# Hybrid encoder layer: neighbourhood, latent and cross attention, gated feed-forward network

A Trainium2 kernel in Tile, and a series of changes to it. Each change is traced through the code, then its result is given.

The kernel streams 496 weight pieces through `wt.piece()`, splits each into a high and a low part, and multiplies them on TensorE against activations split the same way. Softmax, normalisation, transposes and residual additions run as generators in `bg`: each `yield` gives a count, and `bg.tick` inside the matmul loops runs a generator's next step when its count reaches zero or below, so the counts fix where those instructions stand in the code. The pieces lie in `_weights` in the order in which the calls consume them. Slots come from tagged pools, among them four one-bank PSUM tiles under `a` and two two-bank tiles under `pm`. Tile orders reads after earlier writes, and `ordered` keeps the marked instructions in program order.

## The inputs

The reference program's inputs, by name, type and shape:

~~~text
x: float32 [1, 256, 2048]
mem: float32 [1, 256, 2048]
ln_mix: float32 [1, 2048]
w_in: float32 [1, 2048, 3904]
q_norm: float32 [1, 512]
kv_norm: float32 [1, 256]
w_uq: float32 [1, 512, 1536]
w_ukv: float32 [1, 256, 2048]
na_rpb: float32 [1, 8, 15, 31]
na_out_norm: float32 [1, 1024]
mla_out_norm: float32 [1, 1024]
w_out: float32 [1, 2048, 2048]
ln_mem: float32 [1, 2048]
mem_norm: float32 [1, 2048]
w_xq: float32 [1, 2048, 2048]
w_xk: float32 [1, 2048, 2048]
w_xv: float32 [1, 2048, 2048]
w_xo: float32 [1, 2048, 2048]
ln_ffn: float32 [1, 2048]
w_gate: float32 [1, 2048, 5632]
w_up: float32 [1, 2048, 5632]
w_down: float32 [1, 5632, 2048]
final_norm: float32 [2048]
~~~

## The kernel

This version passes the check below.

~~~python
import math
from contextlib import ExitStack
import numpy as np
import concourse.bass as bass
import concourse.tile as tile
from concourse import mybir
from concourse.masks import make_identity
from concourse._compat import with_exitstack
F32 = mybir.dt.float32
F32R = mybir.dt.float32r
BF16 = mybir.dt.bfloat16
AF = mybir.ActivationFunctionType
OP = mybir.AluOpType
AX = mybir.AxisListType
PSUM = bass.MemoryType.PSUM
P = 128
DM = 2048
KB = DM // P
T = 256
TT = T // P
EPS = 1e-6
GW, GR, NCOL = 64, 4, 16
NAH, MLH, XH = 8, 8, 4
RANK_Q, RANK_KV, ROPE = 512, 256, 64
FF = 5632
FHALF = (24, 20)
RPB = 15 * 31
MASKED, BIG = -1e30, 3e38
PE_EL = 1024
CW = 512
KVR = RANK_KV + ROPE
EARLY = KB
N_PIECE = 496
N_RAW = (N_PIECE + 1) // 2
RAWS = 3
SPLITS = 3
HELD = 4
G_MIX, G_MEM, G_XQ, G_FFN, G_Q, G_KV, G_NA, G_ML = 0, 16, 32, 48, 64, 68, 70, 78
N_GAIN = 86
W_EV = 3
W_TR = 5
W_QK, W_EXP, W_PT, W_PV = 6, 2, 8, 6
W_HEADS = 8
W_ROPE = 9
W_BIAS0, W_BIAS = 8, 10
N_WARM = 11
@with_exitstack
def tile_hybrid_encoder(ctx, tc, x, xt, mem, memt, gains, fgain, rope, rpb, weights, out):
    nc = tc.nc
    const = ctx.enter_context(tc.tile_pool(name="const", bufs=1))
    wp = ctx.enter_context(tc.tile_pool(name="wp", bufs=1))
    xsp = ctx.enter_context(tc.tile_pool(name="xsp", bufs=1))
    res = ctx.enter_context(tc.tile_pool(name="res", bufs=1))
    scr = ctx.enter_context(tc.tile_pool(name="scr", bufs=2))
    dram = ctx.enter_context(tc.tile_pool(name="dram", bufs=1, space=bass.MemoryType.DRAM))
    psm = ctx.enter_context(tc.tile_pool(name="psm", bufs=2, space=PSUM))
    psa = ctx.enter_context(tc.tile_pool(name="psa", bufs=4, space=PSUM))
    ordered = tc.keep_in_program_order
    xs = xsp.tile([P, KB, 2, T], F32R, name="xs", tag="xsA")
    xr = res.tile([P, TT, DM], F32, name="xr")
    gain = const.tile([P, N_GAIN], F32, name="gain")
    nc.scalar.dma_start(gain, gains)
    rp = const.tile([P, 2, TT, ROPE], F32, name="rp")
    cos_t, sin_t = rp[:, 0], rp[:, 1]
    xf = {}
    def load_x(j, queue):
        xf[j] = scr.tile([P, 2, T], F32, name="xf", tag=("ev", "gate")[j % 2])
        queue.dma_start(xf[j], x[:, 2 * j:2 * j + 2, :])
    load_x(0, nc.scalar)
    ones = const.tile([P, P], F32, name="ones")
    nc.vector.memset(ones, 1.0)
    neghalf = const.tile([P, TT], F32, name="neghalf")
    nc.vector.memset(neghalf, -0.5)
    ident = const.tile([P, P], F32, name="ident")
    make_identity(nc, ident)
    keep = const.tile([P, GW], F32, name="keep")
    nc.gpsimd.memset(keep, BIG)
    for rr in range(P // GW):
        v = keep[rr * GW:(rr + 1) * GW]
        nc.gpsimd.affine_select(out=v[:, 0:48], in_=v[:, 0:48], pattern=[[1, 48]], base=8, channel_multiplier=-1,
                                compare_op=OP.is_ge, fill=MASKED)
        nc.gpsimd.affine_select(out=v[:, 16:64], in_=v[:, 16:64], pattern=[[-1, 48]], base=-9, channel_multiplier=1,
                                compare_op=OP.is_ge, fill=MASKED)
    ready = const.tile([P, TT], F32, name="ready")
    nc.scalar.activation(ready, neghalf, AF.Copy)
    def split(dst_hi, dst_lo, src, scale=None):
        if scale is None:
            ordered(nc.scalar.activation(dst_hi, src, AF.Copy))
            ordered(nc.vector.tensor_sub(dst_lo, src, dst_hi.bitcast(F32)))
        else:
            ordered(nc.scalar.activation(dst_hi, src, AF.Copy, scale=scale))
            ordered(nc.vector.scalar_tensor_tensor(dst_lo, src, scale, dst_hi.bitcast(F32),
                                           op0=OP.mult, op1=OP.subtract))
    class Weights:
        def __init__(self):
            self.taken = self.done = self.loaded = 0
            self.raw, self.parts = {}, {}
        def load(self, upto):
            while self.loaded < min(upto, N_RAW):
                r = self.loaded
                self.loaded += 1
                self.raw[r] = wp.tile([P, 2 * PE_EL], F32, name="raw", tag="raw", bufs=RAWS)
                if r:
                    n = min(2, N_PIECE - 2 * r) * PE_EL
                    nc.sync.dma_start(self.raw[r][:, :n], weights[r, :, :n])
        def split(self):
            p = self.done
            self.done += 1
            r, j = divmod(p, 2)
            cuts = (0, PE_EL // 2, PE_EL) if p == 0 else (0, PE_EL)
            cuts = [slice(j * PE_EL + a, j * PE_EL + b) for a, b in zip(cuts, cuts[1:])]
            self.load(r + (1 if p < 2 else 1 + j if p < EARLY else RAWS))
            raw = self.raw[r]
            if p < 2:
                for c in cuts:
                    nc.sync.dma_start(raw[:, c], weights[r, :, c])
            if p >= N_PIECE - HELD:
                hi, lo = (self.held[:, p - N_PIECE + HELD, i] for i in range(2))
            else:
                hi = wp.tile([P, PE_EL], F32R, name="whi", tag="whi", bufs=SPLITS)
                lo = wp.tile([P, PE_EL], F32R, name="wlo", tag="wlo", bufs=SPLITS)
            for c in cuts:
                d = slice(c.start - j * PE_EL, c.stop - j * PE_EL)
                split(hi[:, d], lo[:, d], raw[:, c])
            self.parts[p] = hi, lo
        def piece(self):
            ahead = 0 if self.taken < 2 else 1 if self.taken < EARLY else SPLITS - 1
            while self.done <= min(self.taken + ahead, N_PIECE - 1):
                self.split()
            self.taken += 1
            return self.parts.pop(self.taken - 1)
    wt = Weights()
    class Background:
        def __init__(self):
            self.jobs = []
        def add(self, job):
            wait = next(job, None)
            if wait is not None:
                self.jobs.append([wait, job])
        def tick(self, n=1):
            for j in list(self.jobs):
                j[0] -= n
                while j[0] <= 0:
                    wait = next(j[1], None)
                    if wait is None:
                        self.jobs.remove(j)
                        break
                    j[0] = wait
    bg = Background()
    def mm_block(ps, whi, wlo, a, first, last):
        rhs = a.rearrange("p s t -> p (s t)")
        if last and not first:
            ordered(nc.tensor.matmul(ps[:, 0:T], wlo, a[:, 0, :], start=False, stop=False))
            ordered(nc.tensor.matmul(ps, whi, rhs, start=False, stop=True))
        else:
            ordered(nc.tensor.matmul(ps, whi, rhs, start=first, stop=False))
            ordered(nc.tensor.matmul(ps[:, 0:T], wlo, a[:, 0, :], start=False, stop=last))
    def mm_split(ps, a, b, first, last):
        for i, (u, v) in enumerate(((0, 0), (0, 1), (1, 0))):
            ordered(nc.tensor.matmul(ps, a[:, u, :], b[:, v, :], start=first and i == 0, stop=last and i == 2))
    def block(a, k):
        if isinstance(a, list):
            a, k = a[k]
        return a[:, k]
    def linear_fm(a, nk):
        pm = psm.tile([P, 2, 2 * T], F32, name="pm", tag="pm")
        for k in range(nk):
            if k % 4 == 0:
                hi, lo = wt.piece()
            for f in range(2):
                s = slice(k % 4 * T + f * P, k % 4 * T + (f + 1) * P)
                mm_block(pm[:, f, :], hi[:, s], lo[:, s], block(a, k), k == 0, k == nk - 1)
            bg.tick()
        return pm
    def products(o, ak, t, hi, lo, first, last):
        ts_ = slice(t * P, (t + 1) * P)
        ordered(nc.tensor.matmul(o, ak[:, 0, ts_], hi, start=first, stop=False))
        ordered(nc.tensor.matmul(o, ak[:, 0, ts_], lo, start=False, stop=False))
        ordered(nc.tensor.matmul(o, ak[:, 1, ts_], hi, start=False, stop=last))
    def linear(a, nk, pm=None, ks=None, cw=CW, ready=None):
        if pm is None:
            pm = psm.tile([P, TT, CW], F32, name="pm", tag="pm")
        per = PE_EL // cw
        for k in ks or range(nk):
            assert ready is None or ready() > k
            if k % per == 0:
                hi, lo = wt.piece()
            s = slice(k % per * cw, (k % per + 1) * cw)
            ak = block(a, k)
            for t in range(TT):
                o = (pm[t] if isinstance(pm, list) else pm[:, t])[:, 0:cw]
                products(o, ak, t, hi[:, s], lo[:, s], k == 0, k == nk - 1)
            bg.tick(2 if cw == CW else 1)
        return pm
    def combine(pm):
        t = scr.tile([P, 2, T], F32, name="cmt", tag="sq")
        ordered(nc.scalar.activation(t, pm[:, :, T:2 * T], AF.Copy))
        dst = scr.tile([P, 2, T], F32, name="cmu", tag="pr", bufs=3)
        ordered(nc.vector.tensor_add(dst, pm[:, :, 0:T], t))
        return dst
    def sumsq(dst, src, scale=1.0):
        junk = scr.tile([P, CW], F32, name="junk", tag="sq")
        ordered(nc.scalar.activation(junk[:, :src.shape[-1]], src, AF.Square, scale=scale, accum_out=dst))
    def square_into(acc, src, first):
        if first:
            ordered(nc.scalar.activation(acc, src, AF.Square))
        else:
            q = scr.tile([P, 2, T], F32, name="sq", tag="sq")[:, :src.shape[1]]
            ordered(nc.scalar.activation(q, src, AF.Square))
            nc.gpsimd.tensor_tensor(acc, acc, q, op=OP.add)
    def rstd_of(sums, d, name):
        ms = const.tile([P, TT], F32, name=f"ms_{name}")
        ordered(nc.vector.tensor_scalar(ms, sums, 1.0 / d, EPS, op0=OP.mult, op1=OP.add))
        rc = const.tile([P, TT], F32, name=f"rc_{name}")
        nc.gpsimd.tensor_tensor(rc, ms, neghalf, op=OP.pow)
        return rc
    def rstd_parts(parts, d, name):
        sums = const.tile([P, TT], F32, name=f"su_{name}")
        ordered(nc.vector.tensor_reduce(sums, parts, axis=AX.X, op=OP.add))
        return rstd_of(sums, d, name)
    def rstd_col(acc, n, d, name):
        pc = psa.tile([P, 2 * T], F32, name="pc", tag="a")
        for t in range(TT):
            for j in range(n):
                ordered(nc.tensor.matmul(pc[:, t:t + 1], acc[:, j, t * P:(t + 1) * P], ones[:, 0:1],
                                 start=j == 0, stop=j == n - 1))
        return rstd_of(pc[:, 0:TT], d, name)
    rcs = {}
    def rstd_job(acc, n, d, name, ready):
        while not ready():
            yield 1
        yield W_TR
        rcs[name] = rstd_col(acc, n, d, name)
    def evacuate(pm, dst, rc, w=CW):
        for t in range(TT):
            ordered(nc.scalar.activation(dst[:, t, :], pm[:, t, 0:w], AF.Copy, scale=rc[:, t:t + 1]))
    def turn(src, f0, nf=2):
        pt = psa.tile([P, 2, T], F32, name="pt", tag="a")
        for f in range(nf):
            for t in range(TT):
                ordered(nc.tensor.transpose(pt[:, f, t * P:(t + 1) * P], src[:, t, (f0 + f) * P:(f0 + f + 1) * P], ident))
        return pt[:, :nf]
    def turn_job(src, f0, nf, dst, g0=None, wait=2):
        for f in range(0, nf, 2):
            pt = turn(src, f0 + f)
            if g0 is None:
                d = dst(f, 2)
                split(d[:, :, 0, :], d[:, :, 1, :], pt)
            else:
                for j in range(2):
                    d = dst(f + j, 1)
                    split(d[:, 0, 0, :], d[:, 0, 1, :], pt[:, j, :], gain[:, g0 + f + j:g0 + f + j + 1])
            if f + 2 < nf:
                yield wait
    def residual_job(pm, g, rc=None, parts=None, nxt=None, g0=None, name=None):
        cs_ = slice(g * CW, (g + 1) * CW)
        while rc is not None and rc not in rcs:
            yield 1
        for t in range(TT):
            if rc is None:
                ordered(nc.vector.tensor_add(xr[:, t, cs_], xr[:, t, cs_], pm[:, t, :]))
            else:
                ordered(nc.vector.scalar_tensor_tensor(xr[:, t, cs_], pm[:, t, :], rcs[rc][:, t:t + 1], xr[:, t, cs_],
                                               op0=OP.mult, op1=OP.add))
        if nxt is not None:
            yield W_TR
            yield from turn_job(xr, 4 * g, 4, lambda i, n: nxt[:, 4 * g + i:4 * g + i + n], g0 + 4 * g)
        if parts is not None:
            yield 1
            for t in range(TT):
                sumsq(parts[:, t, g:g + 1], xr[:, t, cs_])
            if g == DM // CW - 1 and name:
                rcs[name] = rstd_parts(parts, DM, name)
    def parts_tile(name):
        return const.tile([P, TT, DM // CW], F32, name=f"pa_{name}")
    def split_v(pm, dst, rc=None):
        for t in range(TT):
            v = (pm[t] if isinstance(pm, list) else pm[:, t, :]).rearrange("p (h d) -> p h d", d=P)
            ts_ = slice(t * P, (t + 1) * P)
            split(dst[:, :, 0, ts_], dst[:, :, 1, ts_], v, None if rc is None else rc[:, t:t + 1])
    def softmax_steps(s, scale, pkp, done):
        nm = scr.tile([P, TT], F32, name="nm", tag="nm", bufs=4)
        ordered(nc.vector.tensor_reduce(nm, s, axis=AX.X, op=OP.max, negate=True))
        b, sc = nm, 1.0
        if scale is not None:
            b = scr.tile([P, TT], F32, name="nb", tag="nb", bufs=4)
            ordered(nc.vector.tensor_scalar_mul(b, nm, scale))
            sc = scale
        yield W_EXP
        pr = s if scale is None else scr.tile([P, TT, T], F32, name="pr", tag="pr", bufs=3)
        sums = scr.tile([P, TT], F32, name="sums", tag="sums", bufs=4)
        for t in range(TT):
            ordered(nc.scalar.activation(pr[:, t, :], s[:, t, :], AF.Exp, bias=b[:, t:t + 1], scale=sc,
                                 accum_out=sums[:, t:t + 1]))
        rs = scr.tile([P, TT], F32, name="rs", tag="rs", bufs=4)
        ordered(nc.vector.reciprocal(rs, sums))
        for t in range(TT):
            ordered(nc.vector.tensor_scalar_mul(pr[:, t, :], pr[:, t, :], rs[:, t:t + 1]))
        yield W_PT
        pt = turn(pr, 0)
        pk = pkp.tile([P, TT, 2, T], F32R, name="pk", tag="pk")
        split(pk[:, :, 0, :], pk[:, :, 1, :], pt)
        done(pk)
    def mm_values(py, v, pk):
        for kt in range(TT):
            mm_split(py, v[:, :, kt * P:(kt + 1) * P], pk[:, kt], kt == 0, kt == TT - 1)
    idle = psa.tile([P, 2 * T], F32, name="idle", tag="a")
    for _ in range(N_WARM):
        ordered(nc.tensor.matmul(idle[:, 0:P], ones, ones, start=True, stop=True))
    with ExitStack() as at:
        ap = at.enter_context(tc.tile_pool(name="ap", bufs=1))
        pkp = at.enter_context(tc.tile_pool(name="pkp", bufs=2))
        vy_na = ap.tile([P, NAH, 2, T], F32R, name="vy_na")
        cs = ap.tile([P, 6, 2, T], F32R, name="cs")
        krs = [ap.tile([P, 2, T], F32R, name=f"kr{i}") for i in range(2)]
        for i in range(2):
            nc.gpsimd.memset(krs[i][(1 - i) * ROPE:(2 - i) * ROPE].bitcast(F32), 0.0)
        at_na = ExitStack()
        nap = at_na.enter_context(tc.tile_pool(name="nap", bufs=1))
        bias = nap.tile([P, TT, NAH, T], F32, name="bias")
        nb = NAH * RPB
        skew = dram.tile([GW, nb], F32, name="skew")
        pv = [[psa.tile([P, CW], F32, name="pv", tag="a") for _ in range(TT)] for _ in range(2)]
        px = parts_tile("x")
        def split_x(j):
            for i in range(2):
                k = 2 * j + i
                split(xs[:, k, 0, :], xs[:, k, 1, :], xf[j][:, i, :], gain[:, G_MIX + k:G_MIX + k + 1])
        split_x(0)
        n_x = KB // 2
        for j in range(n_x):
            ks = range(2 * j, 2 * j + 2)
            linear(xs, KB, pv[0], ks)
            if 0 < j < n_x - 1:
                load_x(j + 1, nc.sync)
                split_x(j + 1)
            if j in (3, 4):
                nc.sync.dma_start(xr[:, j - 3, :], xt[:, j - 3, :])
            linear(xs, KB, pv[1], ks)
            if j == 0:
                load_x(1, nc.sync)
                split_x(1)
            if j in (6, 7):
                for g in range(DM // CW):
                    sumsq(px[:, j - 6, g:g + 1], xr[:, j - 6, g * CW:(g + 1) * CW])
        rcs["x"] = rx = rstd_parts(px, DM, "x")
        nc.sync.dma_start(rp, rope)
        nc.sync.dma_start(skew, bass.AP(tensor=rpb.tensor, offset=rpb.offset, ap=[[0, GW], [1, nb]]))
        def load_bias():
            for rr in range(2):
                rows = slice(rr * GW, (rr + 1) * GW)
                for qt in range(TT):
                    yield W_BIAS if rr or qt else W_BIAS0
                    for r2 in range(GR):
                        off = (r2 - (2 * qt + rr) + 7) * 31 + 15
                        nc.sync.dma_start(
                            bias[rows, qt, :, r2 * GW:(r2 + 1) * GW],
                            bass.AP(tensor=skew.tensor, offset=skew.offset + off,
                                    ap=[[nb - 1, GW], [RPB, NAH], [1, GW]]))
            for qt in range(TT):
                for h in range(0, NAH, 4):
                    yield W_BIAS // 3
                    v = bias[:, qt, h:h + 4].rearrange("p h (r c) -> p (h r) c", c=GW)
                    ordered(nc.vector.tensor_tensor(v, v, keep[:, None, :].to_broadcast([P, 4 * GR, GW]), op=OP.min))
        for i in range(2):
            split_v(pv[i], vy_na[:, 4 * i:4 * i + 4], rx)
        bg.add(load_bias())
        def rotate(dst, src, t, n):
            half = ROPE // 2
            c, s = (v[:, t, None, :].to_broadcast([P, n, ROPE]) for v in (cos_t, sin_t))
            b = scr.tile([P, NAH, ROPE], F32, name="rotb", tag="sq")[:, :n]
            ordered(nc.vector.tensor_mul(dst, src, c))
            ordered(nc.vector.tensor_mul(b[:, :, :half], src[:, :, half:], s[:, :, :half]))
            ordered(nc.vector.tensor_mul(b[:, :, half:], src[:, :, :half], s[:, :, half:]))
            ordered(nc.vector.tensor_add(dst, dst, b))
        def compressed(pm, w, name, b0, nb_):
            ss = const.tile([P, TT], F32, name=f"ss_{name}")
            for t in range(TT):
                sumsq(ss[:, t:t + 1], pm[:, t, 0:w], rx[:, t:t + 1])
            if name == "kv":
                kt = scr.tile([P, TT, ROPE], F32, name="kt", tag="kt")
                for t in range(TT):
                    ordered(nc.scalar.activation(kt[:, t, :], pm[:, t, w:w + ROPE], AF.Copy, scale=rx[:, t:t + 1]))
            yield W_EV
            both = const.tile([P, TT], F32, name=f"both_{name}")
            ordered(nc.vector.tensor_mul(both, rx, rstd_of(ss, w, name)))
            yield W_EV
            ct = scr.tile([P, TT, CW], F32, name="ct", tag="ev")
            evacuate(pm, ct[:, :, 0:w], both, w)
            yield W_TR
            yield from turn_job(ct, 0, nb_, lambda i, n: cs[:, b0 + i:b0 + i + n], G_Q + b0, 3)
            if name == "kv":
                kr = scr.tile([P, TT, 2, ROPE], F32, name="kr", tag="kr")
                for t in range(TT):
                    rotate(kr[:, t, 0:1], kt[:, t:t + 1, :], t, 1)
                    nc.gpsimd.tensor_copy(kr[:, t, 1], kr[:, t, 0])
                yield W_TR
                pt = turn(kr.rearrange("p t j c -> p t (j c)"), 0, 1)
                for i in range(2):
                    rows = slice(i * ROPE, (i + 1) * ROPE)
                    split(krs[i][rows, 0, :], krs[i][rows, 1, :], pt[rows, 0, :])
        bg.add(compressed(linear(xs, KB, cw=KVR), RANK_KV, "kv", 4, 2))
        acc_na = ap.tile([P, 1, T], F32, name="acc_na", tag="accy", bufs=2)
        done = {G_NA: 0, G_ML: 0}
        def head_out(vy, h, acc, g0, pk):
            assert done[g0] == h
            done[g0] += 1
            py = psa.tile([P, T], F32, name="py", tag="a")
            mm_values(py, vy[:, h], pk)
            split(vy[:, h, 0, :], vy[:, h, 1, :], py, gain[:, g0 + h:g0 + h + 1])
            square_into(acc, py[:, None, :], h == 0)
        def na_head(h, qt, wait):
            yield wait
            pt = turn(qt, 2 * (h % 2))
            qk = nap.tile([P, 2, 2, T], F32R, name="qk", tag="qk", bufs=2)
            split(qk[:, :, 0, :], qk[:, :, 1, :], pt)
            yield W_QK
            ps = psa.tile([P, TT, T], F32, name="ps", tag="a")
            for t in range(TT):
                mm_split(ps[:, t, :], qk[:, 0, :, t * P:(t + 1) * P], qk[:, 1], True, True)
            s = scr.tile([P, TT, T], F32, name="s", tag="pr", bufs=3)
            ordered(nc.vector.scalar_tensor_tensor(s, ps, P ** -0.5, bias[:, :, h], op0=OP.mult, op1=OP.add))
            got = []
            yield from softmax_steps(s, None, pkp, got.append)
            yield W_PV
            head_out(vy_na, h, acc_na, G_NA, got[0])
        qrs = {}
        def rope_job(pm):
            rt = scr.tile([P, TT, CW], F32, name="rt", tag="ev")
            for t in range(TT):
                v, d = (a[:, t, :].rearrange("p (h c) -> p h c", c=ROPE) for a in (pm, rt))
                rotate(d, v, t, MLH)
            yield W_ROPE
            for f in range(0, 4, 2):
                pt = turn(rt, f)
                qr = ap.tile([P, 2, 2, T], F32R, name="qr", tag="qr", bufs=2)
                split(qr[:, :, 0, :], qr[:, :, 1, :], pt)
                qrs[f], qrs[f + 1] = qr[:, 0], qr[:, 1]
                yield 2
        for i in range(NAH // 2):
            pm = linear(xs, KB)
            qt = scr.tile([P, TT, CW], F32, name="qt", tag="ev")
            evacuate(pm, qt, rx)
            for j in range(2):
                bg.add(na_head(2 * i + j, qt, W_TR + 12 * j))
        bg.add(compressed(linear(xs, KB), RANK_Q, "q", 0, 4))
        ml = xsp.tile([P, KB, 2, T], F32R, name="ml", tag="xsA")
        vy_ml, kns = ml[:, :MLH], ml[:, MLH:]
        acc_ml = ap.tile([P, 1, T], F32, name="acc_ml", tag="accy", bufs=2)
        qns, pools = {}, []
        def mlp():
            if not pools:
                at_na.close()
                pools.append(at.enter_context(tc.tile_pool(name="mlp", bufs=1, reuse_waits="tile")))
            return pools[0]
        def q_job(pair, pm):
            u = combine(pm)
            yield W_EV
            qn = mlp().tile([P, 2, 2, T], F32R, name="qn", tag="qn", bufs=4)
            split(qn[:, :, 0, :], qn[:, :, 1, :], u)
            qns[pair] = qn
        def k_job(pair, pm):
            u = combine(pm)
            yield W_EV
            kn = kns[:, 2 * pair:2 * pair + 2]
            split(kn[:, :, 0, :], kn[:, :, 1, :], u)
        def project_q(pair):
            bg.add(q_job(pair, linear_fm(cs, 4)))
        def project_k(pair):
            hi, lo = wt.piece()
            for i in range(2):
                pm = psm.tile([P, 2, 2 * T], F32, name="pm", tag="pm")
                for k in range(2):
                    for f in range(2):
                        s = slice(k * 512 + i * 256 + f * P, k * 512 + i * 256 + (f + 1) * P)
                        mm_block(pm[:, f, :], hi[:, s], lo[:, s], cs[:, 4 + k], k == 0, k == 1)
                    bg.tick()
                bg.add(k_job(pair + i, pm))
        def project_v(i):
            split_v(linear(cs[:, 4:6], 2), vy_ml[:, 4 * i:4 * i + 4])
        def mla_head(h):
            qn, qr = qns[h // 2][:, h % 2], qrs[h // 2]
            ps = psa.tile([P, TT, T], F32, name="ps", tag="a")
            for t in range(TT):
                ts_ = slice(t * P, (t + 1) * P)
                mm_split(ps[:, t, :], qn[:, :, ts_], kns[:, h], True, False)
                mm_split(ps[:, t, :], qr[:, :, ts_], krs[h % 2], False, True)
            got = []
            yield from softmax_steps(ps, (P + ROPE) ** -0.5, pkp, got.append)
            yield W_PV
            head_out(vy_ml, h, acc_ml, G_ML, got[0])
        def mla_heads():
            for h in range(MLH):
                yield W_HEADS
                bg.add(mla_head(h))
        project_v(0)
        project_k(0)
        project_v(1)
        project_k(2)
        bg.add(rope_job(linear(cs, 4)))
        project_q(0)
        bg.add(mla_heads())
        project_q(1)
        bg.add(rstd_job(acc_na, 1, NAH * P, "na", lambda: done[G_NA] == NAH))
        for g in range(DM // CW):
            if g == 1:
                project_q(2)
                project_q(3)
            bg.add(residual_job(linear(vy_na, NAH, ready=lambda: done[G_NA]), g, rc="na"))
        bg.add(rstd_job(acc_ml, 1, MLH * P, "ml", lambda: done[G_ML] == MLH))
    hp = ctx.enter_context(tc.tile_pool(name="hp", bufs=1, reuse_waits="tile"))
    xsb = ctx.enter_context(tc.tile_pool(name="xsb", bufs=1, reuse_waits="tile"))
    x2s = xsb.tile([P, KB, 2, T], F32R, name="x2s", tag="xsB")
    p2 = parts_tile("x2")
    for g in range(DM // CW):
        bg.add(residual_job(linear(vy_ml, MLH, ready=lambda: done[G_ML]), g, "ml", p2, x2s, G_XQ, "x2"))
    with ExitStack() as at:
        pkp = at.enter_context(tc.tile_pool(name="pkx", bufs=XH, reuse_waits="tile"))
        ms = xsp.tile([P, KB, 2, T], F32R, name="ms", tag="xsA")
        pmm = parts_tile("m")
        qx = hp.tile([P, TT, DM], F32, name="qx", tag="hp")
        def load_mem():
            for i in range(4):
                r = hp.tile([P, 4, T], F32, name="mraw", tag="mraw", bufs=1)
                nc.sync.dma_start(r, mem[:, 4 * i:4 * i + 4, :])
                yield 8
                for j in range(0, 4, 2):
                    yield 8
                    for k in range(4 * i + j, 4 * i + j + 2):
                        split(ms[:, k, 0, :], ms[:, k, 1, :], r[:, k - 4 * i, :], gain[:, G_MEM + k:G_MEM + k + 1])
            for g in range(DM // CW):
                r = scr.tile([P, TT, CW], F32, name="mtok", tag="gate")
                nc.sync.dma_start(r, memt[:, :, g * CW:(g + 1) * CW])
                yield 12
                for t in range(TT):
                    sumsq(pmm[:, t, g:g + 1], r[:, t, :])
                yield 2
            rcs["m"] = rstd_parts(pmm, DM, "m")
        bg.add(load_mem())
        for g in range(XH):
            pm = linear(x2s, KB)
            evacuate(pm, qx[:, :, g * CW:(g + 1) * CW], rcs["x2"])
        kqv = xsb.tile([P, KB, 2, T], F32R, name="kqv", tag="xsB")
        kvx = [kqv[:, 4 * i:4 * i + 4] for i in range(2)]
        qxs = [kqv[:, 8 + 4 * i:12 + 4 * i] for i in range(2)]
        pks = {}
        def xk_job(h, pm):
            kn, qn = kvx[h % 2], qxs[h % 2]
            kt = scr.tile([P, TT, CW], F32, name="kt", tag="ev")
            evacuate(pm, kt, rcs["m"])
            yield 1
            yield from turn_job(qx, 4 * h, 4, lambda i, n: qn[:, i:i + n])
            yield 2
            yield from turn_job(kt, 0, 4, lambda i, n: kn[:, i:i + n])
            yield W_QK
            ps = psa.tile([P, TT, T], F32, name="ps", tag="a")
            for t in range(TT):
                for j in range(4):
                    mm_split(ps[:, t, :], qn[:, j, :, t * P:(t + 1) * P], kn[:, j], j == 0, j == 3)
            yield from softmax_steps(ps, 512 ** -0.5, pkp, lambda pk: pks.update({h: pk}))
        for h in range(XH):
            bg.add(xk_job(h, linear(ms, KB)))
        osa = hp.tile([P, KB // 2, 2, T], F32R, name="os", tag="hp")
        os_ = [(osa, k) for k in range(KB // 2)] + [(kqv, k) for k in range(KB // 2, KB)]
        def xv_job(h, pm):
            vn = kvx[h % 2]
            split_v(pm, vn, rcs["m"])
            yield W_PV
            for j in range(4):
                py = psa.tile([P, T], F32, name="py", tag="a")
                mm_values(py, vn[:, j], pks[h])
                o = block(os_, 4 * h + j)
                split(o[:, 0, :], o[:, 1, :], py)
                yield 2
        for h in range(XH):
            bg.add(xv_job(h, linear(ms, KB)))
        x3s = xsp.tile([P, KB, 2, T], F32R, name="x3s", tag="xsA")
        p3 = parts_tile("x3")
        for g in range(DM // CW):
            bg.add(residual_job(linear(os_, KB), g, None, p3, x3s, G_FFN, "x3"))
    fg = xsb.tile([P, DM], F32, name="fg")
    nc.sync.dma_start(fg, fgain)
    p4 = parts_tile("x4")
    def hidden_job(h, k, gate, pu):
        u = scr.tile([P, TT, CW], F32, name="u", tag="ev")
        for t in range(TT):
            ordered(nc.vector.scalar_tensor_tensor(u[:, t, :], pu[:, t, :], rcs["x3"][:, t:t + 1], gate[:, t, :],
                                           op0=OP.mult, op1=OP.mult))
        yield W_TR
        yield from turn_job(u, 0, 4, lambda i, n: h[:, k + i:k + i + n])
    def last_job(pm, g):
        yield from residual_job(pm, g, None, p4)
        for t in range(TT):
            yield 2
            c = slice(g * CW, (g + 1) * CW)
            ordered(nc.vector.tensor_mul(xr[:, t, c], xr[:, t, c], fg[:, c]))
    n_g = DM // CW
    for half, nf in enumerate(FHALF):
        ha = xsb.tile([P, KB, 2, T], F32R, name="ha", tag="xsB")
        hb = hp.tile([P, KB // 2, 2, T], F32R, name="hb", tag="hp")
        hs = [(ha, k) for k in range(KB)] + [(hb, k) for k in range(nf - KB)]
        for g in range(nf // 4):
            pm = linear(x3s, KB)
            gate = scr.tile([P, TT, CW], F32, name="gate", tag="gate")
            for t in range(TT):
                ordered(nc.scalar.activation(gate[:, t, :], pm[:, t, :], AF.Silu, scale=rcs["x3"][:, t:t + 1]))
            h, k = hs[4 * g]
            bg.add(hidden_job(h, k, gate, linear(x3s, KB)))
        if half == 0:
            for g in range(n_g):
                bg.add(residual_job(linear(hs, nf), g))
            continue
        wt.held = xsp.tile([P, HELD, 2, PE_EL], F32R, name="held", tag="xsA")
        for g in range(n_g - 1):
            bg.add(last_job(linear(hs, nf), g))
    kh = nf - HELD * PE_EL // CW
    pl = [psa.tile([P, CW], F32, name="pl", tag="a") for _ in range(TT)]
    linear(hs, nf, pl, range(kh))
    c, c1 = slice((n_g - 1) * CW, n_g * CW), slice((n_g - 2) * CW, (n_g - 1) * CW)
    base, ms4, r4 = (const.tile([P, TT], F32, name=n) for n in ("base", "ms4", "r4"))
    for t in range(TT):
        ordered(nc.vector.tensor_reduce(base[:, t:t + 1], p4[:, t, 0:n_g - 1], axis=AX.X, op=OP.add))
    ordered(nc.vector.tensor_scalar(base, base, 1.0 / DM, EPS, op0=OP.mult, op1=OP.add))
    parts = []
    for t in range(TT):
        for k in range(kh, nf):
            j, i = divmod((k - kh) * CW, PE_EL)
            if t == 0 and i == 0:
                parts.append(wt.piece())
            hi, lo = parts[j]
            products(pl[t], block(hs, k), t, hi[:, i:i + CW], lo[:, i:i + CW], False, k == nf - 1)
            bg.tick()
        ordered(nc.vector.tensor_add(xr[:, t, c], xr[:, t, c], pl[t]))
        sumsq(p4[:, t, n_g - 1:n_g], xr[:, t, c])
        ordered(nc.vector.scalar_tensor_tensor(ms4[:, t:t + 1], p4[:, t, n_g - 1:n_g], 1.0 / DM, base[:, t:t + 1],
                                       op0=OP.mult, op1=OP.add))
        r = r4[:, t:t + 1]
        nc.gpsimd.tensor_tensor(r, ms4[:, t:t + 1], neghalf[:, 0:1], op=OP.pow)
        ordered(nc.scalar.activation(xr[:, t, 0:c1.start], xr[:, t, 0:c1.start], AF.Copy, scale=r))
        nc.scalar.dma_start(out[:, t, 0:c1.start], xr[:, t, 0:c1.start])
        ordered(nc.vector.tensor_scalar_mul(xr[:, t, c1], xr[:, t, c1], r))
        ordered(nc.vector.scalar_tensor_tensor(xr[:, t, c], xr[:, t, c], r, fg[:, c], op0=OP.mult, op1=OP.mult))
        nc.sync.dma_start(out[:, t, c1.start:], xr[:, t, c1.start:])
def _pieces(w, cw):
    k, n = w.shape
    w = w.reshape(k // P, P, n // cw, cw).transpose(2, 1, 0, 3).reshape(n // cw, P, -1)
    per = w.shape[2] // PE_EL
    return w.reshape(n // cw, P, per, PE_EL).transpose(0, 2, 1, 3).reshape(-1, P, PE_EL)
def _weights(a):
    w = a["w_in"][0]
    n = NAH * P
    c0, c1 = 3 * n, 3 * n + RANK_Q
    qk = np.concatenate([w[:, :n].reshape(DM, NAH, P), w[:, n:2 * n].reshape(DM, NAH, P)], axis=2)
    per = PE_EL // KVR
    kvr = np.zeros((-(-KB // per) * per, P, KVR), np.float32)
    kvr[:KB] = w[:, c1:].reshape(KB, P, KVR)
    kvr = kvr.reshape(-1, per, P, KVR).transpose(0, 2, 1, 3).reshape(-1, P, per * KVR)
    kvr = np.pad(kvr, ((0, 0), (0, 0), (0, PE_EL - per * KVR)))
    seq = [_pieces(w[:, 2 * n:3 * n], CW).reshape(2, -1, P, PE_EL).transpose(1, 0, 2, 3).reshape(-1, P, PE_EL), kvr, _pieces(qk.reshape(DM, 2 * n), CW), _pieces(w[:, c0:c1], CW)]
    uq = a["w_uq"][0].reshape(RANK_Q, MLH, P + ROPE)
    nope = _pieces(uq[:, :, :P].reshape(RANK_Q, -1), T)
    rot = _pieces(uq[:, :, P:].reshape(RANK_Q, -1), CW)
    ukv = a["w_ukv"][0].reshape(RANK_KV, MLH, 2 * P)
    uk = _pieces(ukv[:, :, :P].reshape(RANK_KV, -1), CW)
    uv = _pieces(ukv[:, :, P:].reshape(RANK_KV, -1), CW)
    o1, o2 = (_pieces(v, CW) for v in np.split(a["w_out"][0], 2))
    seq += [uv[:1], uk[:1], uv[1:], uk[1:], rot, nope[:2], o1[:4], nope[2:], o1[4:], o2]
    seq += [_pieces(a[k][0], CW) for k in ("w_xq", "w_xk", "w_xv", "w_xo")]
    g, u = (a[k][0].reshape(DM, FF // CW, CW) for k in ("w_gate", "w_up"))
    gu = _pieces(np.stack([g, u], axis=2).reshape(DM, 2 * FF), CW)
    k0, j0 = 0, 0
    for nf in FHALF:
        seq.append(gu[j0:j0 + 4 * nf])
        seq.append(_pieces(a["w_down"][0][k0 * P:(k0 + nf) * P], CW))
        k0, j0 = k0 + nf, j0 + 4 * nf
    out = np.zeros((N_RAW, P, 2, PE_EL), np.float32)
    i = 0
    for s in seq:
        for p in s:
            out[i // 2, :, i % 2] = p
            i += 1
    assert i == N_PIECE
    return out.reshape(N_RAW, P, 2 * PE_EL)
def _layout(a):
    a = {k: np.asarray(v) for k, v in a.items()}
    d = {}
    fm = lambda v: np.ascontiguousarray(v[0].T.reshape(KB, P, T).transpose(1, 0, 2))
    tm = lambda v: np.ascontiguousarray(v[0].reshape(TT, P, DM).transpose(1, 0, 2))
    d["x"], d["mem"], d["xt"], d["memt"] = fm(a["x"]), fm(a["mem"]), tm(a["x"]), tm(a["mem"])
    col = lambda v: v.reshape(-1, P).T
    d["gains"] = np.ascontiguousarray(np.concatenate(
        [col(a[n]) for n in ("ln_mix", "mem_norm", "ln_mem", "ln_ffn", "q_norm", "kv_norm",
                             "na_out_norm", "mla_out_norm")], axis=1))
    d["fgain"] = np.ascontiguousarray(np.broadcast_to(a["final_norm"].reshape(1, DM), (P, DM)))
    inv = (1.0 / (np.float32(10000.0) ** (np.arange(0, ROPE, 2, dtype=np.float32) / np.float32(ROPE)))).astype(np.float32)
    ang = (np.arange(T, dtype=np.float32)[:, None] * inv[None, :]).astype(np.float32)
    cos, sin = np.cos(ang), np.sin(ang)
    tab = np.stack([np.concatenate([cos, cos], axis=1), np.concatenate([-sin, sin], axis=1)])
    d["rope"] = np.ascontiguousarray(tab.reshape(2, TT, P, ROPE).transpose(2, 0, 1, 3), dtype=np.float32)
    d["rpb"] = np.ascontiguousarray(a["na_rpb"][0])
    d["weights"] = _weights(a)
    return d
_ORDER = ("x", "xt", "mem", "memt", "gains", "fgain", "rope", "rpb", "weights")
def kernel(**inputs):
    import concourse.bacc as bacc
    from concourse.bass_utils import run_bass_kernel_spmd
    laid = _layout(inputs)
    nc = bacc.Bacc("TRN2", target_bir_lowering=False, num_devices=1)
    arrays, args = {}, []
    for name in _ORDER:
        arrays[f"in_{name}"] = laid[name]
        args.append(nc.dram_tensor(f"in_{name}", laid[name].shape, F32, kind="ExternalInput").ap())
    args.append(nc.dram_tensor("out", (P, TT, DM), F32, kind="ExternalOutput").ap())
    with tile.TileContext(nc) as tc:
        tile_hybrid_encoder(tc, *args)
    r = run_bass_kernel_spmd(nc, [arrays], core_ids=[0])
    got = np.asarray(r.results[0]["out"])
    return np.ascontiguousarray(got.transpose(1, 0, 2)).reshape(1, T, DM)
~~~

## The check

Each version is built for the chip and then run in the instruction-level simulator with its race detector on. The run must end, and the outputs must be finite and agree with the reference within bounds. A version can fail by a data race (a PSUM bank conflict among them), a semaphore race, a deadlock, NaN or inf, wrong values, a read of memory that it has not written, or a refusal by the build. The simulator fills memory that was never written with NaN and refuses most reads of bytes that still belong to an earlier tile. Tile gives a tile its slot at its first write; tiles of one tag take their slots in the order in which the code first writes them, while other ready work may be reordered; a deadlock over slots is found when the kernel is built.

## Change 1, to the kernel above

~~~diff
--- before.py
+++ after.py
@@ -39,7 +39,7 @@
 N_GAIN = 86
 W_EV = 3
 W_TR = 5
-W_QK, W_EXP, W_PT, W_PV = 6, 2, 8, 6
+W_QK, W_EXP, W_PT, W_PV = 6, 3, 8, 6
 W_HEADS = 8
 W_ROPE = 9
 W_BIAS0, W_BIAS = 8, 10
@@ -290,12 +290,12 @@
         pr = s if scale is None else scr.tile([P, TT, T], F32, name="pr", tag="pr", bufs=3)
         sums = scr.tile([P, TT], F32, name="sums", tag="sums", bufs=4)
         for t in range(TT):
-            ordered(nc.scalar.activation(pr[:, t, :], s[:, t, :], AF.Exp, bias=b[:, t:t + 1], scale=sc,
-                                 accum_out=sums[:, t:t + 1]))
+            nc.scalar.activation(pr[:, t, :], s[:, t, :], AF.Exp, bias=b[:, t:t + 1], scale=sc,
+                                 accum_out=sums[:, t:t + 1])
         rs = scr.tile([P, TT], F32, name="rs", tag="rs", bufs=4)
-        ordered(nc.vector.reciprocal(rs, sums))
+        nc.vector.reciprocal(rs, sums)
         for t in range(TT):
-            ordered(nc.vector.tensor_scalar_mul(pr[:, t, :], pr[:, t, :], rs[:, t:t + 1]))
+            nc.scalar.activation(pr[:, t, :], pr[:, t, :], AF.Copy, scale=rs[:, t:t + 1])
         yield W_PT
         pt = turn(pr, 0)
         pk = pkp.tile([P, TT, 2, T], F32R, name="pk", tag="pk")
@@ -306,7 +306,7 @@
             mm_split(py, v[:, :, kt * P:(kt + 1) * P], pk[:, kt], kt == 0, kt == TT - 1)
     idle = psa.tile([P, 2 * T], F32, name="idle", tag="a")
     for _ in range(N_WARM):
-        ordered(nc.tensor.matmul(idle[:, 0:P], ones, ones, start=True, stop=True))
+        nc.tensor.matmul(idle[:, 0:P], ones, ones, start=True, stop=True)
     with ExitStack() as at:
         ap = at.enter_context(tc.tile_pool(name="ap", bufs=1))
         pkp = at.enter_context(tc.tile_pool(name="pkp", bufs=2))
@@ -340,9 +340,9 @@
             if j == 0:
                 load_x(1, nc.sync)
                 split_x(1)
-            if j in (6, 7):
+            if j in (5, 6):
                 for g in range(DM // CW):
-                    sumsq(px[:, j - 6, g:g + 1], xr[:, j - 6, g * CW:(g + 1) * CW])
+                    sumsq(px[:, j - 5, g:g + 1], xr[:, j - 5, g * CW:(g + 1) * CW])
         rcs["x"] = rx = rstd_parts(px, DM, "x")
         nc.sync.dma_start(rp, rope)
         nc.sync.dma_start(skew, bass.AP(tensor=rpb.tensor, offset=rpb.offset, ap=[[0, GW], [1, nb]]))
@@ -359,9 +359,9 @@
                                     ap=[[nb - 1, GW], [RPB, NAH], [1, GW]]))
             for qt in range(TT):
                 for h in range(0, NAH, 4):
-                    yield W_BIAS // 3
+                    yield W_BIAS // 2
                     v = bias[:, qt, h:h + 4].rearrange("p h (r c) -> p (h r) c", c=GW)
-                    ordered(nc.vector.tensor_tensor(v, v, keep[:, None, :].to_broadcast([P, 4 * GR, GW]), op=OP.min))
+                    nc.vector.tensor_tensor(v, v, keep[:, None, :].to_broadcast([P, 4 * GR, GW]), op=OP.min)
         for i in range(2):
             split_v(pv[i], vy_na[:, 4 * i:4 * i + 4], rx)
         bg.add(load_bias())
@@ -369,10 +369,10 @@
             half = ROPE // 2
             c, s = (v[:, t, None, :].to_broadcast([P, n, ROPE]) for v in (cos_t, sin_t))
             b = scr.tile([P, NAH, ROPE], F32, name="rotb", tag="sq")[:, :n]
-            ordered(nc.vector.tensor_mul(dst, src, c))
-            ordered(nc.vector.tensor_mul(b[:, :, :half], src[:, :, half:], s[:, :, :half]))
-            ordered(nc.vector.tensor_mul(b[:, :, half:], src[:, :, :half], s[:, :, half:]))
-            ordered(nc.vector.tensor_add(dst, dst, b))
+            nc.vector.tensor_mul(dst, src, c)
+            nc.vector.tensor_mul(b[:, :, :half], src[:, :, half:], s[:, :, :half])
+            nc.vector.tensor_mul(b[:, :, half:], src[:, :, :half], s[:, :, half:])
+            nc.vector.tensor_add(dst, dst, b)
         def compressed(pm, w, name, b0, nb_):
             ss = const.tile([P, TT], F32, name=f"ss_{name}")
             for t in range(TT):
@@ -380,10 +380,10 @@
             if name == "kv":
                 kt = scr.tile([P, TT, ROPE], F32, name="kt", tag="kt")
                 for t in range(TT):
-                    ordered(nc.scalar.activation(kt[:, t, :], pm[:, t, w:w + ROPE], AF.Copy, scale=rx[:, t:t + 1]))
+                    nc.scalar.activation(kt[:, t, :], pm[:, t, w:w + ROPE], AF.Copy, scale=rx[:, t:t + 1])
             yield W_EV
             both = const.tile([P, TT], F32, name=f"both_{name}")
-            ordered(nc.vector.tensor_mul(both, rx, rstd_of(ss, w, name)))
+            nc.vector.tensor_mul(both, rx, rstd_of(ss, w, name))
             yield W_EV
             ct = scr.tile([P, TT, CW], F32, name="ct", tag="ev")
             evacuate(pm, ct[:, :, 0:w], both, w)
@@ -491,7 +491,7 @@
             head_out(vy_ml, h, acc_ml, G_ML, got[0])
         def mla_heads():
             for h in range(MLH):
-                yield W_HEADS
+                yield W_HEADS if h else W_ROPE - 3
                 bg.add(mla_head(h))
         project_v(0)
         project_k(0)
~~~

The change drops `ordered` from instructions in the softmax, rotation, bias masking, `compressed` and warm-up, moves the softmax normalisation to `nc.scalar.activation`, and shifts several waits and the `px` sums. Two things are to be checked: whether `qrs[0]` is set when `mla_head(0)` first reads it, and whether the unordered first writes of `sums`, `rs`, `pr` and `rotb` get slots without a cyclic wait.

`rope_job` enters `bg.jobs` with `W_ROPE`, 9, and `mla_heads` enters after `project_q(0)` with `W_ROPE - 3`, 6. The four ticks of `project_q(0)` leave 5 for `rope_job`; the four of `project_q(1)` leave 1 and 2. The first `bg.tick(2)` of `linear(vy_na, ...)` releases both. `tick` walks `list(self.jobs)` in order of insertion, so `qrs[0]` is set before `bg.add(mla_head(h))` runs.

`sums` and `rs` are written and last read within one step: one of four slots is live. Every user of tag `sq` also ends within its step, `rotb` with `nc.vector.tensor_add(dst, dst, b)`. Tag `pr` peaks at three of three: head 1, the `cmu` of `q_job(2)`, head 2. Head 1 is turned one tick later, before `q_job(3)` writes. Slot waits therefore point only at earlier code.

With `W_BIAS // 2` = 5, heads 0 to 3 are masked at k = 13 of the first and k = 3 of the second neighbourhood `linear`; head 0 reads `bias` at k = 5 of the second.

Verdict: it passes the check.

Result: the version passed the check.

## Change 2, on top of change 1

~~~diff
--- before.py
+++ after.py
@@ -39,7 +39,7 @@
 N_GAIN = 86
 W_EV = 3
 W_TR = 5
-W_QK, W_EXP, W_PT, W_PV = 6, 3, 8, 6
+W_QK, W_EXP, W_PT, W_PV = 6, 2, 8, 6
 W_HEADS = 8
 W_ROPE = 9
 W_BIAS0, W_BIAS = 8, 10
@@ -290,12 +290,12 @@
         pr = s if scale is None else scr.tile([P, TT, T], F32, name="pr", tag="pr", bufs=3)
         sums = scr.tile([P, TT], F32, name="sums", tag="sums", bufs=4)
         for t in range(TT):
-            nc.scalar.activation(pr[:, t, :], s[:, t, :], AF.Exp, bias=b[:, t:t + 1], scale=sc,
-                                 accum_out=sums[:, t:t + 1])
+            ordered(nc.scalar.activation(pr[:, t, :], s[:, t, :], AF.Exp, bias=b[:, t:t + 1], scale=sc,
+                                 accum_out=sums[:, t:t + 1]))
         rs = scr.tile([P, TT], F32, name="rs", tag="rs", bufs=4)
-        nc.vector.reciprocal(rs, sums)
+        ordered(nc.vector.reciprocal(rs, sums))
         for t in range(TT):
-            nc.scalar.activation(pr[:, t, :], pr[:, t, :], AF.Copy, scale=rs[:, t:t + 1])
+            ordered(nc.vector.tensor_scalar_mul(pr[:, t, :], pr[:, t, :], rs[:, t:t + 1]))
         yield W_PT
         pt = turn(pr, 0)
         pk = pkp.tile([P, TT, 2, T], F32R, name="pk", tag="pk")
@@ -380,10 +380,10 @@
             if name == "kv":
                 kt = scr.tile([P, TT, ROPE], F32, name="kt", tag="kt")
                 for t in range(TT):
-                    nc.scalar.activation(kt[:, t, :], pm[:, t, w:w + ROPE], AF.Copy, scale=rx[:, t:t + 1])
+                    ordered(nc.scalar.activation(kt[:, t, :], pm[:, t, w:w + ROPE], AF.Copy, scale=rx[:, t:t + 1]))
             yield W_EV
             both = const.tile([P, TT], F32, name=f"both_{name}")
-            nc.vector.tensor_mul(both, rx, rstd_of(ss, w, name))
+            ordered(nc.vector.tensor_mul(both, rx, rstd_of(ss, w, name)))
             yield W_EV
             ct = scr.tile([P, TT, CW], F32, name="ct", tag="ev")
             evacuate(pm, ct[:, :, 0:w], both, w)
@@ -491,7 +491,7 @@
             head_out(vy_ml, h, acc_ml, G_ML, got[0])
         def mla_heads():
             for h in range(MLH):
-                yield W_HEADS if h else W_ROPE - 3
+                yield W_HEADS
                 bg.add(mla_head(h))
         project_v(0)
         project_k(0)
~~~

The change puts the softmax steps and part of `compressed` back under `ordered`, returns the normalisation to `nc.vector`, and restores `W_EXP` and the first wait of `mla_heads`. Two things are to be checked: whether the ordered softmax instructions and the still unordered `rotate` get their slots without a cyclic wait, and whether `done[G_ML]` exceeds `k` at every step of `linear` over `vy_ml`.

`sums` and `rs` are written and read inside one step of `softmax_steps`, one live tile of four. A latent head's `pr` lasts from the exponential to `turn(pr, 0)`, 8 ticks. Head 1 writes its `pr` at k = 6 of the first `vy_na` product and is turned at k = 1 of `project_q(3)`; it stands before head 2 in `jobs`, so head 2 writes its own afterwards in that tick. With the `cmu` of `q_job(2)` two of three slots are taken. `rotate` reads `rotb` for the last time in `nc.vector.tensor_add(dst, dst, b)`, before the next `sq` tile is written. Ordered and unordered writers alike wait only for earlier code.

`mla_heads` waits 8 before each head. `project_q(1)` takes four, so head 0 enters at k = 1 of the first `vy_na` product, and heads 6 and 7 at k = 5 of the third and k = 1 of the fourth. A head needs 2, 8 and 6 ticks to `head_out`. Head 6 ends at k = 5 of the fourth, so `done[G_ML]` is 7 when `vy_ml` starts. Head 7 ends at k = 1, giving 8 from k = 2 onward.

Verdict: it passes the check.

Result: the version passed the check.

## Change 3, to the kernel above

~~~diff
--- before.py
+++ after.py
@@ -39,7 +39,7 @@
 N_GAIN = 86
 W_EV = 3
 W_TR = 5
-W_QK, W_EXP, W_PT, W_PV = 6, 2, 8, 6
+W_QK, W_EXP, W_PT, W_PV = 6, 3, 8, 6
 W_HEADS = 8
 W_ROPE = 9
 W_BIAS0, W_BIAS = 8, 10
@@ -295,7 +295,7 @@
         rs = scr.tile([P, TT], F32, name="rs", tag="rs", bufs=4)
         ordered(nc.vector.reciprocal(rs, sums))
         for t in range(TT):
-            ordered(nc.vector.tensor_scalar_mul(pr[:, t, :], pr[:, t, :], rs[:, t:t + 1]))
+            ordered(nc.scalar.activation(pr[:, t, :], pr[:, t, :], AF.Copy, scale=rs[:, t:t + 1]))
         yield W_PT
         pt = turn(pr, 0)
         pk = pkp.tile([P, TT, 2, T], F32R, name="pk", tag="pk")
@@ -340,9 +340,9 @@
             if j == 0:
                 load_x(1, nc.sync)
                 split_x(1)
-            if j in (6, 7):
+            if j in (5, 6):
                 for g in range(DM // CW):
-                    sumsq(px[:, j - 6, g:g + 1], xr[:, j - 6, g * CW:(g + 1) * CW])
+                    sumsq(px[:, j - 5, g:g + 1], xr[:, j - 5, g * CW:(g + 1) * CW])
         rcs["x"] = rx = rstd_parts(px, DM, "x")
         nc.sync.dma_start(rp, rope)
         nc.sync.dma_start(skew, bass.AP(tensor=rpb.tensor, offset=rpb.offset, ap=[[0, GW], [1, nb]]))
@@ -491,7 +491,7 @@
             head_out(vy_ml, h, acc_ml, G_ML, got[0])
         def mla_heads():
             for h in range(MLH):
-                yield W_HEADS
+                yield W_HEADS if h else W_ROPE - 3
                 bg.add(mla_head(h))
         project_v(0)
         project_k(0)
@@ -513,7 +513,7 @@
     x2s = xsb.tile([P, KB, 2, T], F32R, name="x2s", tag="xsB")
     p2 = parts_tile("x2")
     for g in range(DM // CW):
-        bg.add(residual_job(linear(vy_ml, MLH, ready=lambda: done[G_ML]), g, "ml", p2, x2s, G_XQ, "x2"))
+        bg.add(residual_job(linear(vy_ml, MLH), g, "ml", p2, x2s, G_XQ, "x2"))
     with ExitStack() as at:
         pkp = at.enter_context(tc.tile_pool(name="pkx", bufs=XH, reuse_waits="tile"))
         ms = xsp.tile([P, KB, 2, T], F32R, name="ms", tag="xsA")
@@ -529,7 +529,7 @@
                     for k in range(4 * i + j, 4 * i + j + 2):
                         split(ms[:, k, 0, :], ms[:, k, 1, :], r[:, k - 4 * i, :], gain[:, G_MEM + k:G_MEM + k + 1])
             for g in range(DM // CW):
-                r = scr.tile([P, TT, CW], F32, name="mtok", tag="gate")
+                r = hp.tile([P, TT, CW], F32, name="mtok", tag="mraw", bufs=1)
                 nc.sync.dma_start(r, memt[:, :, g * CW:(g + 1) * CW])
                 yield 12
                 for t in range(TT):
@@ -584,8 +584,8 @@
     def hidden_job(h, k, gate, pu):
         u = scr.tile([P, TT, CW], F32, name="u", tag="ev")
         for t in range(TT):
-            ordered(nc.vector.scalar_tensor_tensor(u[:, t, :], pu[:, t, :], rcs["x3"][:, t:t + 1], gate[:, t, :],
-                                           op0=OP.mult, op1=OP.mult))
+            nc.vector.scalar_tensor_tensor(u[:, t, :], pu[:, t, :], rcs["x3"][:, t:t + 1], gate[:, t, :],
+                                           op0=OP.mult, op1=OP.mult)
         yield W_TR
         yield from turn_job(u, 0, 4, lambda i, n: h[:, k + i:k + i + n])
     def last_job(pm, g):
@@ -593,7 +593,7 @@
         for t in range(TT):
             yield 2
             c = slice(g * CW, (g + 1) * CW)
-            ordered(nc.vector.tensor_mul(xr[:, t, c], xr[:, t, c], fg[:, c]))
+            nc.vector.tensor_mul(xr[:, t, c], xr[:, t, c], fg[:, c])
     n_g = DM // CW
     for half, nf in enumerate(FHALF):
         ha = xsb.tile([P, KB, 2, T], F32R, name="ha", tag="xsB")
~~~

The change normalises the softmax on ScalarE, alters several waits, moves the `px` sums earlier, drops the `ready` argument for `vy_ml`, places `mtok` under tag `mraw`, and unorders two multiplies. Two things are to be checked: whether every `vy_ml` head is written before `linear` reads it, and whether each `mtok` can take the single `mraw` slot once its previous tile has been read.

`mla_heads` waits 6, then 8 per head. Four ticks pass in `project_q(1)`, so head 0 enters at k = 0 of the first `vy_na` product, where `rope_job`, earlier in `jobs`, has just set `qrs[0]`. Head 6 enters at k = 4 of the third product and head 7 at k = 0 of the fourth. At `bg.tick(2)` the waits 3, 8 and 6 take two, four and three steps. Head 6 runs `head_out` at k = 5 of the fourth product; head 7 does so at k = 1 of the first `vy_ml` product. `linear` reads `vy_ml[:, 7]` at k = 7, so every head is written in code before its read, without the assertion.

`mraw` and `mtok` both take 4 KiB per partition in the one `mraw` slot. `load_mem` splits the last blocks of an `mraw` before the next `dma_start`, and runs both `sumsq` calls on an `mtok` before it loads another. Each load waits only for readers earlier in the code. The counts add up to 4 × 24 + 4 × 14 = 152 ticks; the first `xk_job` reads `rcs["m"]` after 160.

Verdict: it passes the check.

Result: the version passed the check.

## Change 4, on top of change 3

~~~diff
--- before.py
+++ after.py
@@ -513,7 +513,7 @@
     x2s = xsb.tile([P, KB, 2, T], F32R, name="x2s", tag="xsB")
     p2 = parts_tile("x2")
     for g in range(DM // CW):
-        bg.add(residual_job(linear(vy_ml, MLH), g, "ml", p2, x2s, G_XQ, "x2"))
+        bg.add(residual_job(linear(vy_ml, MLH, ready=lambda: done[G_ML]), g, "ml", p2, x2s, G_XQ, "x2"))
     with ExitStack() as at:
         pkp = at.enter_context(tc.tile_pool(name="pkx", bufs=XH, reuse_waits="tile"))
         ms = xsp.tile([P, KB, 2, T], F32R, name="ms", tag="xsA")
@@ -529,7 +529,7 @@
                     for k in range(4 * i + j, 4 * i + j + 2):
                         split(ms[:, k, 0, :], ms[:, k, 1, :], r[:, k - 4 * i, :], gain[:, G_MEM + k:G_MEM + k + 1])
             for g in range(DM // CW):
-                r = hp.tile([P, TT, CW], F32, name="mtok", tag="mraw", bufs=1)
+                r = scr.tile([P, TT, CW], F32, name="mtok", tag="gate")
                 nc.sync.dma_start(r, memt[:, :, g * CW:(g + 1) * CW])
                 yield 12
                 for t in range(TT):
@@ -584,8 +584,8 @@
     def hidden_job(h, k, gate, pu):
         u = scr.tile([P, TT, CW], F32, name="u", tag="ev")
         for t in range(TT):
-            nc.vector.scalar_tensor_tensor(u[:, t, :], pu[:, t, :], rcs["x3"][:, t:t + 1], gate[:, t, :],
-                                           op0=OP.mult, op1=OP.mult)
+            ordered(nc.vector.scalar_tensor_tensor(u[:, t, :], pu[:, t, :], rcs["x3"][:, t:t + 1], gate[:, t, :],
+                                           op0=OP.mult, op1=OP.mult))
         yield W_TR
         yield from turn_job(u, 0, 4, lambda i, n: h[:, k + i:k + i + n])
     def last_job(pm, g):
@@ -593,7 +593,7 @@
         for t in range(TT):
             yield 2
             c = slice(g * CW, (g + 1) * CW)
-            nc.vector.tensor_mul(xr[:, t, c], xr[:, t, c], fg[:, c])
+            ordered(nc.vector.tensor_mul(xr[:, t, c], xr[:, t, c], fg[:, c]))
     n_g = DM // CW
     for half, nf in enumerate(FHALF):
         ha = xsb.tile([P, KB, 2, T], F32R, name="ha", tag="xsB")
~~~

The change restores the `ready` argument for `vy_ml`, returns `mtok` to the `gate` tag of `scr`, and puts the multiplies of `hidden_job` and `last_job` back under `ordered`. Two things are to be checked: whether `done[G_ML]` exceeds `k` each time `linear` asserts it under the current waits, and whether each `mtok` gets a `gate` slot without waiting on work queued behind it.

`mla_heads` is added before `project_q(1)` with 6, and four ticks leave 2. Head 0 enters at k = 0 of the first `vy_na` product, and each further head 8 ticks later: head 2 inside `project_q(2)`, head 6 at k = 4 of the third product, head 7 at k = 0 of the fourth. With `W_EXP` = 3, `W_PT` = 8 and `W_PV` = 6, a head takes two, four and three steps of `bg.tick(2)`. Head 6 raises `done[G_ML]` to 7 at k = 5 of the fourth product. The first `vy_ml` product asserts 7 > 0 and 7 > 1; the tick after k = 1 runs head 7's `head_out`, and from k = 2 the count is 8.

Tag `gate` has two slots in `scr`. Its `xf` tiles were last read in the opening loop, and the `gate` tiles of the feed-forward part are first written long after `load_mem` ends, at tick 152. In between, each `mtok` is read by both `sumsq` calls before the next `dma_start`, so one slot is taken and one is free. The restored `ordered` multiplies read only operands written earlier.

Verdict: it passes the check.

Result: the version passed the check.

## Change 5, on top of change 4

~~~diff
--- before.py
+++ after.py
@@ -664,7 +664,7 @@
     uk = _pieces(ukv[:, :, :P].reshape(RANK_KV, -1), CW)
     uv = _pieces(ukv[:, :, P:].reshape(RANK_KV, -1), CW)
     o1, o2 = (_pieces(v, CW) for v in np.split(a["w_out"][0], 2))
-    seq += [uv[:1], uk[:1], uv[1:], uk[1:], rot, nope[:2], o1[:4], nope[2:], o1[4:], o2]
+    seq += [uv[:1], uk[:1], uv[1:], nope[:1], rot, nope[1:2], o1[:4], uk[1:], nope[2:], o1[4:], o2]
     seq += [_pieces(a[k][0], CW) for k in ("w_xq", "w_xk", "w_xv", "w_xo")]
     g, u = (a[k][0].reshape(DM, FF // CW, CW) for k in ("w_gate", "w_up"))
     gu = _pieces(np.stack([g, u], axis=2).reshape(DM, 2 * FF), CW)
~~~

The change reorders `seq` in `_weights`, so that the first `nope` piece precedes `rot` and `uk[1:]` follows `o1[:4]`. Two things are to be checked: whether each `wt.piece()` call in `project_k`, `project_q`, `rope_job`'s `linear` and the `vy_na` products receives the block that call multiplies, and whether `seq` holds every piece exactly once, for a total of `N_PIECE`.

All blocks are `[P, PE_EL]`, so any piece fits any call and only position ties them together. The calls run `project_v(0)`, `project_k(0)`, `project_v(1)`, `project_k(2)`, the rotary `linear` (two pieces), `project_q(0)`, `project_q(1)`, the first `vy_na` product (four), `project_q(2)`, `project_q(3)`. The new `seq` hands them uv 0, uk 0, uv 1, nope 0, both rot pieces, nope 1, o1 0, then o1 1, 2, 3 and uk 1, then nope 2 and 3.

`project_k(2)` thus multiplies `cs[:, 4:6]` by query weights, so `kns[:, 4:]`, the keys of heads 4 to 7, is wrong. `project_q(0)` builds the queries of heads 2 and 3 in `qns[0]`, and `project_q(1)` uses an output-projection block. The first residual columns of `xr` are summed with o1 shifted by one piece and uk 1 at the end.

Every piece occurs once and both lists hold 42, so `assert i == N_PIECE` holds at 496. Nothing is unwritten or misplaced in memory. The run ends with finite numbers, and the wrong keys, queries and projection flow through `xr` into the whole output.

Verdict: it gives wrong values.

Result: the version gave wrong values.

~~~text
output 0 (1, 256, 2048): relative error 1.348e+00 (under 2e-2 is asked for); farthest at (0, 91, 1476): 7.780806064605713 for -11.411772727966309
~~~

## Change 6, on top of change 4

~~~diff
--- before.py
+++ after.py
@@ -40,7 +40,7 @@
 W_EV = 3
 W_TR = 5
 W_QK, W_EXP, W_PT, W_PV = 6, 3, 8, 6
-W_HEADS = 8
+W_HEADS = 7
 W_ROPE = 9
 W_BIAS0, W_BIAS = 8, 10
 N_WARM = 11
@@ -491,19 +491,19 @@
             head_out(vy_ml, h, acc_ml, G_ML, got[0])
         def mla_heads():
             for h in range(MLH):
-                yield W_HEADS if h else W_ROPE - 3
+                yield W_HEADS if h else W_ROPE
                 bg.add(mla_head(h))
         project_v(0)
         project_k(0)
         project_v(1)
-        project_k(2)
+        project_q(0)
         bg.add(rope_job(linear(cs, 4)))
-        project_q(0)
+        project_q(1)
         bg.add(mla_heads())
-        project_q(1)
         bg.add(rstd_job(acc_na, 1, NAH * P, "na", lambda: done[G_NA] == NAH))
         for g in range(DM // CW):
             if g == 1:
+                project_k(2)
                 project_q(2)
                 project_q(3)
             bg.add(residual_job(linear(vy_na, NAH, ready=lambda: done[G_NA]), g, rc="na"))
~~~

The change calls `project_q(0)` and `project_q(1)` around the rope projection, defers `project_k(2)` into the `g == 1` step, and alters `W_HEADS` and the first wait of `mla_heads`. Two things are to be checked: whether `kns[:, 4:]` is written before `mla_head(4)` reads it, and whether the order of `wt.piece()` calls matches the order of `seq` in `_weights`.

`project_k(2)` adds `k_job(2)` after its second tick and `k_job(3)` at its end, each with `W_EV` = 3. Their splits fall at k = 0 and k = 2 of `project_q(2)`, while `mla_head(4)` enters at k = 5 of the product that follows. `kns[:, 4:]` is written in time.

`seq` still has `uk[1:]` after `uv[1:]`, but the fourth call is now `project_q(0)`. It multiplies a key piece, and `project_q(1)` receives nope 0. That alone gives finite wrong numbers, seen only in the comparison at the end.

An earlier stop lies in `cs`. The "q" job of `compressed` holds 3 when `project_v(0)` begins; 2 + 2 ticks compute `both`, the third tick of `project_k(0)` runs `evacuate`, and 1 + 2 + 2 more reach `turn_job`. It writes `cs[:, 0:2]` and waits 3. `project_q(0)` enters `linear_fm(cs, 4)` at once: k = 0 and k = 1 leave 1, and at k = 2 `mm_block` reads `cs[:, 2]` before the tick that issues its split. No earlier write orders that matmul, so it reads bytes of `cs` that nothing has written.

Verdict: it reads memory that it has not written, or goes out of bounds.

Result: the version read memory that it had not written, or went out of bounds.

~~~text
RuntimeError: Attempt to read data for sbuf tensor cs_129 (id: 17) accessed memory that's uninitialized
~~~
